# A change to a kernel

A Trainium2 kernel in Tile. Each change is traced through the code before it is run; then its result is given, and at the end why.

## The inputs

From the reference program:

~~~python
D_MODEL = 1024
BATCH = 1
SEQ = 512
DEPTH = 1
MIX_WIDTH = D_MODEL
CONV_WIDTH = MIX_WIDTH // 2
FFT_WIDTH = MIX_WIDTH - CONV_WIDTH
GROUP_DIM = 64
CONV_HEADS = CONV_WIDTH // GROUP_DIM
FFT_GROUPS = FFT_WIDTH // GROUP_DIM
IN_PROJ_WIDTH = 3 * CONV_WIDTH + FFT_WIDTH
CONV_K = 3
MEM_LEN = 256
XATTN_HEADS = 4
XATTN_HEAD_DIM = D_MODEL // XATTN_HEADS
N_EXPERTS = 32
TOP_K = 4
D_EXPERT = D_MODEL
SWIGLU_LIMIT = 7.0
SWIGLU_ALPHA = 1.702
ROW_BLOCK = 128
EPS = 1e-5
CHUNK = 64
QBLK = 128
MIX_WIDTH_2 = D_MODEL
DIFF_QK_DIM = 64
DIFF_V_DIM = 2 * DIFF_QK_DIM
DIFF_HEADS = (MIX_WIDTH_2 // 2) // DIFF_V_DIM
SB_DIM = 64
SB_HEADS = (MIX_WIDTH_2 // 2) // SB_DIM
NUM_BUCKETS = 32
MAX_DISTANCE = 128
D_FF = ((8 * D_MODEL + 3 * 256 - 1) // (3 * 256)) * 256
EPS_2 = 1e-6
DIFF_Q_COLS = DIFF_HEADS * 2 * DIFF_QK_DIM
DIFF_V_COLS = DIFF_HEADS * DIFF_V_DIM
SB_COLS = SB_HEADS * SB_DIM
IN_COLS = 2 * DIFF_Q_COLS + DIFF_V_COLS + 3 * SB_COLS
_drawn_inputs = setup_inputs
def setup_inputs(seed=0):
    out = dict(first_inputs(seed))
    for name, value in second_inputs(seed + 1).items():
        if name != "x":
            out[name + "_2"] = value
    return out
def setup_inputs(seed=0):
    import zlib
    import numpy as np
    out = dict(_drawn_inputs(seed))
    spreads = {}
    factors = {'norm_xattn': 5.584,
     'norm_mem': 3.624,
     'b_gate_up': 5.017,
     'b_down': 4.83,
     'lambda_q1_2': 7.143,
     'lambda_k1_2': 6.05,
     'lambda_q2_2': 181.504,
     'diff_out_norm_w_2': 2.798,
     'norm_ffn': 3.097,
     'b_router': 4.413,
     'lambda_k2_2': 64.0,
     'sb_out_norm_w_2': 3.622,
     'norm2_w_2': 2.748}
    for name, (base, spread) in spreads.items():
        noise = np.random.default_rng([zlib.crc32(name.encode()), seed]).standard_normal(out[name].shape)
        drawn = base * np.exp(spread * noise) if base else spread * noise
        out[name] = __import__('jax').numpy.asarray(drawn.astype(out[name].dtype))
    for name, factor in factors.items():
        out[name] = (out[name] * factor).astype(out[name].dtype)
    return out
~~~

## The kernel

This version passes the check below. Parts that the changes do not touch are left out, as marked.

~~~python
import math
from contextlib import ExitStack
import numpy as np
import concourse.bass as bass
import concourse.tile as tile
from concourse import mybir
from concourse.masks import make_identity
from concourse._compat import with_exitstack
F32 = mybir.dt.float32
F32R = mybir.dt.float32r
F16 = mybir.dt.float16
BF = mybir.dt.bfloat16
# ... lines 13 to 16 left out
P = 128
S = 512
D = 1024
NT = S // P
# ... lines 21 to 24 left out
EPS_2 = 1e-6
NEG = -1.0e30
# ... lines 27 to 30 left out
K = 4
# ... lines 32 to 41 left out
(C_MIX, C_CONV, C_FFT, C_XATT, C_MEM, C_TAPS, C_N1, C_N2, C_SB, C_DIFF, C_Q, C_K, C_FFN,
 C_FIN, N_ROWS) = (0, 8, 12, 16, 24, 32, 44, 52, 60, 61, 62, 63, 64, 72, 80)
def shape_constants():
    t = np.arange(S)
    a = 2 * np.pi * (np.outer(t, t) % S) / S
    seq = np.stack([np.cos(a), -np.sin(a)]) / math.sqrt(S)
# ... lines 48 to 61 left out
def block_kernel(ctx: ExitStack, tc: tile.TileContext, a: dict, out: bass.AP, start="mix", stop="tail"):
    nc = tc.nc
    ctx.enter_context(tc.manual_schedule())
    const = ctx.enter_context(tc.tile_pool(name="const", bufs=1))
    keep = ctx.enter_context(tc.tile_pool(name="keep", bufs=1))
    rawp = ctx.enter_context(tc.tile_pool(name="rawp", bufs=RAW))
    hlp = ctx.enter_context(tc.tile_pool(name="hlp", bufs=2))
    dram = ctx.enter_context(tc.tile_pool(name="dram", bufs=1, space=bass.MemoryType.DRAM))
    psp = ctx.enter_context(tc.tile_pool(name="psp", bufs=8, space=bass.MemoryType.PSUM))
    def bank(dt=F32):
        return psp.tile([P, 512], dt, tag="b", name="b")
    def cols(w, c, n=256):
        return w.rearrange("(k p) f -> p k f", p=P)[:, :, c * n:(c + 1) * n]
    stream = []
    w_in = a["w_in"][0]
# ... lines 77 to 82 stand in the diff
        wide[len(stream)] = j
        stream.append(ap)
    phases = ["mix", "moe", "tail"]
    run = phases[phases.index(start):phases.index(stop) + 1]
    if "mix" in run:
        for c in range(4):
            add(f"k{c}", cols(a["w_k"][0], c))
        for n, c in (("u0", 6), ("c0", 2), ("v0", 4), ("b0", 0), ("c1", 3), ("v1", 5), ("u1", 7), ("b1", 1)):
            add(n, cols(w_in, c))
# ... lines 92 to 110 left out
                        add((e - 1, "dn", k), dn[:, 2 * k:2 * k + 2, :], j)
                        j += 1
    if "tail" in run:
        w2 = a["w_in_2"][0]
        for u in range(2):
            for n, base in (("sq", 6), ("sk", 8), ("sv", 10)):
                add((n, u), cols(w2, base + u))
        for u in range(2):
# ... lines 119 to 124 stand in the diff
            for c in fs:
                add(("fg", c), cols(a["w_gate_2"][0], c))
                add(("fu", c), cols(a["w_up_2"][0], c))
            k0, k1 = 2 * fs[0], 2 * fs[-1] + 2
            for half in range(2):
                for c, k in enumerate(range(k0, k1, 4)):
                    add(("fd", part, half, c), wd[:, k:min(k + 4, k1), half * 512:half * 512 + 512])
    raws, parts = {}, {}
    state = {"load": 0, "split": 0, "use": 0, "held": None}
# ... lines 134 to 139 stand in the diff
            i = state["load"]
            key = raw_pool(i)
            waiting = sum(raw_pool(q) == key for q in raws)
            if key and key not in pools or waiting == (RAW2 if key else RAW):
                return
            ap = stream[i]
            r = (pools[key] if key else rawp).tile(list(ap.shape), F32, tag="raw", name="raw")
            nc.sync.dma_start(r, ap)
            raws[i] = r
            state["load"] += 1
    def split_to(n):
        while state["split"] < min(n, len(stream)):
            i = state["split"]
            key = hl_pool(i)
            first = max(state["use"] - 1, 0) if state["held"] is None else state["held"]
# ... lines 155 to 165 stand in the diff
            state["split"] += 1
            load_to(i + 1 + RAW + RAW2)
    def chunk(name):
        i = plan[name]
        assert i == state["use"], (name, i, state)
        state["use"] += 1
        split_to(i + 4)
        return parts.pop(i)
    def mm3(ps, terms, first=True, last=True):
# ... lines 175 to 179 left out
    def evac(ps, hi, lo, gain=None):
        if gain is None:
            nc.scalar.activation(hi, ps, AF.Copy)
            nc.vector.tensor_tensor(lo, ps, hi.bitcast(F32), ALU.subtract)
        else:
            nc.scalar.activation(hi, ps, AF.Copy, scale=gain)
            nc.vector.scalar_tensor_tensor(lo, ps, gain, hi.bitcast(F32), ALU.mult, ALU.subtract)
    h3d = dram.tile([S, D], F32, name="h3d")
    yd = dram.tile([S, K, D], F32, name="yd")
    btab = dram.tile([4, 640], F32, name="btab")
# ... lines 190 to 199 left out
    lam = const.tile([P, 4], F32, name="lam")
    gq = const.tile([P, 2], F32, name="gq")
    gn1 = const.tile([P, 8], F32, name="gn1")
    mo = ExitStack()
    const = mo.enter_context(tc.tile_pool(name="mconst", bufs=1))
# ... lines 205 to 209 left out
    before = const.tile([P, P], BF, name="before")
# ... lines 211 to 221 left out
    def column_constants(vrow):
# ... lines 223 to 229 left out
        for name, r in (("sb_out_norm_w_2", C_SB), ("q_norm_w_2", C_Q), ("k_norm_w_2", C_K)):
            for j in range(2):
                nc.scalar.dma_start(vrow[r:r + 1, 64 * j:64 * j + 64], a[name])
        ps = bank()
# ... lines 234 to 238 left out
    def col(c):
        return vcol[:, c:c + 1]
    def slot(shape, dt=F32R):
        return pools["slots"].tile(shape, dt, tag="s", name="s")
    def hl8(n):
        r = []
        for j in range(n // 4):
            h, l = slot([P, 4, 512]), slot([P, 4, 512])
            r += [(h[:, k, :], l[:, k, :]) for k in range(4)]
        return r
    def rows(v, n):
        return bass.AP(tensor=v.tensor, offset=v.offset, ap=[[0, P], [1, n]])
    def power(t):
        nc.gpsimd.tensor_tensor(t, t, mhalf[:, :t.shape[-1]], ALU.pow)
    def rstd(ssq, n, eps, out):
        nc.vector.tensor_scalar(out, ssq, 1.0 / n, eps, ALU.mult, ALU.add)
        power(out)
    def flip(src, n, dt, dst, gain=None):
        ps = bank()
        for i in range(n):
            nc.tensor.transpose(ps[:, i * P:(i + 1) * P], src[:, i, dt * P:(dt + 1) * P], ident)
        evac(ps[:, :n * P], *dst, gain)
    def spread(r, n, pool, tag):
        ps = bank()
# ... lines 263 to 267 left out
    def proj_T(name, src, n=512, late=None, tick=None):
        h, l = chunk(name)
        r = [bank(), bank()]
        for k0, k1 in ((0, 4), (4, 8)) if late is None else ((0, 6), (6, 8)):
            if k0 == 6:
                late()
# ... lines 274 to 279 left out
    def proj_N(name, src, n, tick=None):
        h, l = chunk(name)
        for tt in range(n // 2):
            ps = bank().rearrange("p (t c) -> p t c", t=2)
# ... lines 284 to 288 left out
            yield ps
    class Residual:
# ... lines 291 to 294 left out
        def grown(self, c, i):
            j = self.pool.tile([P, 256], F32, tag="junk", name="junk", bufs=1)
            nc.scalar.activation(j, x[:, i, c * 256:(c + 1) * 256], AF.Square, accum_out=self.ss[:, i, c:c + 1])
        def visit_to(self, c):
            while len(self.done) < min(c, 4):
# ... lines 300 to 302 left out
                self.done.append(n)
        def rstd(self, eps):
            r = self.pool.tile([P, NT], F32, tag="rs" + self.tag, name="r", bufs=1)
            nc.vector.tensor_reduce(r, self.ss, AX, ALU.add)
            rstd(r, D, eps, r)
            return r
# ... lines 309 to 312 left out
    def tail_constants(tmp):
        nc.vector.tensor_copy(idb, ident)
        nc.gpsimd.memset(neg, 0.0)
        nc.gpsimd.affine_select(out=neg, in_=neg, pattern=[[-1, P]], compare_op=ALU.is_gt, fill=NEG, base=0,
# ... lines 317 to 323 left out
        for q in range(2):
            nc.vector.scalar_tensor_tensor(lv[:, 2 * q, :], lv[:, 2 * q, :], 1.0, lv[:, 2 * q + 1, :], ALU.mult,
                                           ALU.mult, accum_out=lam[:, q:q + 1])
        nc.scalar.activation(lam[:, 0:2], lam[:, 0:2], AF.Exp)
        nc.vector.memset(lam[:, 2:3], 1.0)
        nc.vector.scalar_tensor_tensor(lam[:, 3:4], lam[:, 1:2], -LAMBDA_INIT, lam[:, 0:1], ALU.add, ALU.subtract)
        nc.vector.tensor_scalar(gq[:, 0:1], col(C_Q), 0.125, None, ALU.mult)
        nc.vector.tensor_scalar(gq[:, 1:2], col(C_DIFF), 1.0 - LAMBDA_INIT, None, ALU.mult)
# ... lines 332 to 337 left out
        for c0, c1 in ((0, 512), (512, 640)):
            ps = bank()
            nc.tensor.matmul(ps[:4, :c1 - c0], rb, bo[:, c0:c1], start=True, stop=True)
            nc.vector.tensor_copy(bs[:, c0:c1], ps[:4, :c1 - c0])
        nc.gpsimd.dma_start(btab, bs)
    def mixing():
        pre = ExitStack()
        pools["slots"] = pre.enter_context(tc.tile_pool(name="b8", bufs=13))
        sc = pre.enter_context(tc.tile_pool(name="sc", bufs=2))
        def wide2(nm, bufs=4):
            return sc.tile([P, 512], F32, tag="t2", name=nm, bufs=bufs)
        rm = sc.tile([P, NM], F32, tag="rm", name="rm", bufs=1)
        mem = slot([P, NM, D], F32)
# ... lines 351 to 356 left out
        column_constants(slot([N_ROWS, P], F32))
        router_constants()
        if "tail" in run:
            t_ = [slot([P, 4, 512], F32) for _ in range(2)]
            pieces = [t_[0][:, 0, 0:256].rearrange("p (a b) -> p a b", b=64), t_[0][:32, 0, 256:260],
                      t_[0].rearrange("p a b -> p (a b)")[:32, 512:1152], t_[1].rearrange("p a b -> p (a b)")[:4, 0:640]]
            tail_constants(lambda shape: pieces.pop(0))
        rm2 = sc.tile([P, NM, 2], F32, tag="rm2", name="rm2", bufs=1)
        mh, ml = slot([P, ND, M]), slot([P, ND, M])
        memT = [(mh[:, k, :], ml[:, k, :]) for k in range(ND)]
        for i in range(NM):
            for h in range(2):
                j = wide2("sq")
                nc.scalar.activation(j, mem[:, i, h * 512:h * 512 + 512], AF.Square,
                                     accum_out=rm2[:, i, h:h + 1])
        for dt in range(ND):
            flip(mem, NM, dt, memT[dt], col(C_MEM + dt))
        nc.vector.tensor_reduce(rm, rm2, AX, ALU.add)
        rstd(rm, D, EPS, rm)
        def scaled(ps, r, hi, lo):
            t = wide2("sc")[:, :ps.shape[-1]]
            nc.vector.tensor_tensor(t, ps, r, ALU.mult)
            nc.scalar.activation(hi, t, AF.Copy)
            nc.vector.tensor_tensor(lo, t, hi.bitcast(F32), ALU.subtract)
        kh, kl = slot([P, ND, M]), slot([P, ND, M])
# ... lines 382 to 385 left out
        for c in range(4):
# ... lines 387 to 391 left out
            if c == 1:
                for i in range(NT):
                    for h in range(2):
                        j = wide2("sq")
                        nc.scalar.activation(j, x[:, i, h * 512:h * 512 + 512], AF.Square,
                                             accum_out=r02[:, i, h:h + 1])
                nc.vector.tensor_reduce(r0, r02, AX, ALU.add)
                rstd(r0, D, EPS, r0)
            if c > 0:
                for dt in range(3 * c - 3, min(3 * c, ND)):
                    flip(x, NT, dt, hT[dt], col(C_MIX + dt))
        rb = spread(r0, NT, sc, "rb")
        rb2 = sc.tile([P, S], F32, tag="rb2", name="rb2", bufs=1)
# ... lines 405 to 413 left out
        def u_half(c):
            t = slot([P, 2, 2, S])
# ... lines 416 to 418 left out
        def channel_dft(c, u):
            h, l = slot([P, NT, 2, 256]), slot([P, NT, 2, 256])
            ab.append((h, l))
            for j in range(2):
                for tt in range(2):
                    ps = bank().rearrange("p (t c) -> p t c", t=2)
# ... lines 425 to 428 left out
                    evac(ps, h[:, t, j, :], l[:, t, j, :])
        def square(t, which):
            q = wide2("sq")
# ... lines 432 to 437 left out
        def token_rstd(which):
            ps = bank()
# ... lines 440 to 442 left out
            rstd(ps[:, :NT], 512, EPS, r)
            return r
        def conv_half(c):
            cg = []
            for ps in proj_T(f"c{c}", hT):
                t = sc.tile([P, 512], F32, tag="cg", name="cg")
                nc.vector.tensor_tensor(t, ps, rb2, ALU.mult)
                cg.append(t)
            yield
            for j, ps in enumerate(proj_T(f"v{c}", hT)):
# ... lines 453 to 457 left out
                nc.vector.tensor_scalar(t, cv[:, 0:512], col(k), None, ALU.mult)
                nc.vector.scalar_tensor_tensor(t, cv[:, 1:513], col(k + 4), t, ALU.mult, ALU.add)
                nc.vector.scalar_tensor_tensor(t, cv[:, 2:514], col(k + 8), t, ALU.mult, ALU.add)
                nc.gpsimd.tensor_tensor(t, t, rb, ALU.mult)
            yield
            if not yT:
                yT.update(enumerate(hl8(4)))
            for j, ps in enumerate(proj_T(f"b{c}", hT)):
# ... lines 466 to 469 left out
                evac(t, yT[ct][0], yT[ct][1], col(C_CONV + ct))
        g0, g1 = conv_half(0), conv_half(1)
        u = u_half(0)
        next(g0)
        channel_dft(0, u)
        next(g0)
        next(g0, None)
        next(g1)
        next(g1)
        u = u_half(1)
        next(g1, None)
        channel_dft(1, u)
        yT.update((4 + k, v) for k, v in enumerate(hl8(4)))
        yps = [bank() for _ in range(4)]
        for q in range(2):
            h, l = chunk(f"dft{q}")
            s = slice(q * P, (q + 1) * P)
            for ct in range(4):
                mm3(yps[ct], [(*(t[:, i, ct % 2, s] for t in ab[ct // 2]), h[:, i, :], l[:, i, :])
                              for i in range(NT)], q == 0, q == 1)
                if q == 1:
                    square(yps[ct], "f")
                    evac(yps[ct], *yT[4 + ct], col(C_FFT + ct))
# ... lines 493 to 522 left out
        def q_chunk(c, late=None):
# ... lines 524 to 622 left out
    def router_visits(room):
        lg.append(bank())
        waiting = []
        def product():
            dt, h, l = waiting.pop(0)
            nc.tensor.matmul(lg[0], ws[:, dt, :], h, start=(dt == 0), stop=False)
            nc.tensor.matmul(lg[0], ws[:, dt, :], l, start=False, stop=(dt == ND - 1))
        def visit(dt):
# ... lines 631 to 635 left out
            waiting.append((dt, h, l))
            if dt == ND - 1:
                while waiting:
                    product()
        return visit
    def moe():
        me = ExitStack()
        pools["raw"] = me.enter_context(tc.tile_pool(name="raw2", bufs=RAW2))
        pools["hl"] = me.enter_context(tc.tile_pool(name="hl2", bufs=2))
# ... lines 645 to 652 left out
        rp = rt.enter_context(tc.tile_pool(name="rp", bufs=1))
# ... lines 654 to 657 left out
        ps = bank()
# ... lines 659 to 687 left out
        pos = bank()[:, :(NT + 1) * NE].rearrange("p (i e) -> p i e", e=NE)
# ... lines 689 to 693 left out
        def mark(pe, one=None):
            if one is None:
# ... lines 696 to 699 left out
        def slots(one, te, res):
            ps = bank()[:, :4].rearrange("p (e c) -> p e c", c=4)
# ... lines 702 to 708 left out
        def gather(t, idx):
            nc.gpsimd.indirect_dma_start(out=t, out_offset=None, in_=h3d[:, :],
                                         in_offset=bass.IndirectOffsetOnAxis(ap=idx, axis=0),
                                         bounds_check=S - 1, oob_is_err=False)
        def scatter(t, idx):
            nc.gpsimd.indirect_dma_start(out=yd[:, :, :].rearrange("t k d -> (t k) d"),
                                         out_offset=bass.IndirectOffsetOnAxis(ap=idx, axis=0),
                                         in_=t, in_offset=None, bounds_check=K * S - 1, oob_is_err=False)
# ... lines 717 to 722 left out
        for e in range(2):
            slots(mark(pm[:, :, e:e + 1]), tab[:, :, e, :], idx[:, e:e + 1, :])
# ... lines 725 to 729 left out
        nc.vector.reciprocal(gs, gs)
# ... lines 731 to 752 left out
        pr = rp.tile([P, NT, K, NE], F32, name="pr")
        nc.vector.tensor_tensor(pr, oh, gate[:, :, :, None].to_broadcast([P, NT, K, NE]), ALU.mult)
        nc.vector.tensor_reduce(gd[:, :, 0, :], pr.rearrange("p i k e -> p i e k"), AX, ALU.add)
        for q in (1, 2):
            nc.gpsimd.tensor_copy(gd[:, :, q, :], gd[:, :, 0, :])
        ps = bank()
# ... lines 759 to 778 left out
        def turn(t):
            h = m2.tile([P, ND, P], F32R, tag="xh", name="xh")
            l = m2.tile([P, ND, P], F32R, tag="xl", name="xl")
            for q in range(2):
                ps = bank().rearrange("p (k t) -> p k t", t=P)
# ... lines 784 to 786 left out
                evac(ps, h[:, 4 * q:4 * q + 4, :], l[:, 4 * q:4 * q + 4, :])
            return h, l
        def up(xt, half, se, get):
            xh, xl = xt
            ps = [bank(), bank()]
# ... lines 792 to 794 left out
            for k in range(2):
                for s in range(2):
                    wh, wl = get(half, k, s)
                    for kk in range(4):
                        q = 4 * k + kk
                        nc.tensor.matmul(ps[s], xh[:, q, :], wh[:, kk, :], start=False, stop=False)
                        nc.tensor.matmul(ps[s], xl[:, q, :], wh[:, kk, :], start=False, stop=False)
                    for kk in range(4):
                        q = 4 * k + kk
                        nc.tensor.matmul(ps[s], xh[:, q, :], wl[:, kk, :], start=False, stop=(q == ND - 1))
# ... lines 805 to 813 left out
        def act_T(u):
            ps = bank()
# ... lines 816 to 819 left out
            evac(ps.rearrange("p (k t) -> p k t", t=P), h, l)
            return h, l
        def down(ps, at, half, get):
            ah, al = at
            for k in range(2):
                wh, wl = get(2 * half + k)
                for kk in range(2):
                    q = 2 * k + kk
                    first, last = half == 0 and q == 0, half == 1 and q == 3
                    for s in range(2):
                        c = slice(s * 512, s * 512 + 512)
                        nc.tensor.matmul(ps[s], ah[:, q, :], wh[:, kk, c], start=first, stop=False)
                        nc.tensor.matmul(ps[s], al[:, q, :], wh[:, kk, c], start=False, stop=False)
                    for s in range(2):
                        c = slice(s * 512, s * 512 + 512)
                        nc.tensor.matmul(ps[s], ah[:, q, :], wl[:, kk, c], start=False, stop=last)
        def finish(a0, u1, get, step=lambda: None):
            a1 = act_T(u1)
            pd = [bank(), bank()]
# ... lines 839 to 848 left out
        with tc.For_i(0, over) as j:
            e = nc.values_load(ovi[0:1, bass.ds(j, 1)], min_val=0, max_val=NE - 1)
            with tc.tile_pool(name="ov", bufs=1) as ov:
                pe = ov.tile([P, NT], F32, name="pe")
                nc.vector.tensor_copy(pe, pm[:, :, bass.ds(e, 1)].rearrange("p i e -> p (i e)"))
                o = ov.tile([P, 1], F32, name="o")
                nc.vector.tensor_copy(o, ovf[:, bass.ds(j, 1)])
                nc.vector.tensor_scalar(pe, pe, o, None, ALU.subtract)
                te = ov.tile([P, NT, 1, 4], F16, name="te")
                nc.vector.tensor_copy(te, tab[:, :, bass.ds(e, 1), :])
                se = ov.tile([2 * NE, 1], F32R, name="se")
                nc.vector.tensor_copy(se, sel[:, bass.ds(e, 1)].bitcast(F32))
                ix = ov.tile([P, 1, 2], I32, name="ix")
                slots(mark(pe[:, :, None]), te[:, :, 0, :], ix)
# ... lines 863 to 866 left out
                def fetch(w, k, n, c, m):
                    h = pools["hl"].tile([P, n, m], F32R, tag="hi", name="wh")
                    l = pools["hl"].tile([P, n, m], F32R, tag="lo", name="wl")
                    for q in range(0, n, n // 2):
                        r = ov.tile([P, n // 2, m], F32, tag="raw", name="raw")
                        nc.sync.dma_start(r, w.rearrange("e (k p) f -> p (e k) f", p=P)
                                          [:, bass.ds(e * ND + (k + q), n // 2), c:c + m])
# ... lines 874 to 881 left out
        def fold_bias():
            for i in range(NT):
                for s in range(2):
                    c = slice(s * 512, s * 512 + 512)
                    ps = bank()
# ... lines 887 to 890 left out
        def ask(n):
            for i, k in back[:n]:
                t = pools["raw"].tile([P, 2, D], F32, tag="raw", name="yt")
                nc.sync.dma_start(t, yd[i * P:(i + 1) * P, k:k + 2, :])
                coming.extend((t[:, q, :], i, k + q) for q in range(2))
# ... lines 896 to 904 left out
        def add_back(n):
            for _ in range(n):
                t, i, k = coming.pop(0)
# ... lines 908 to 910 left out
        def rows_of(pd):
            yh = m2.tile([P, D], F32R, tag="xh", name="yh")
            yl = m2.tile([P, D], F32R, tag="xl", name="yl")
            for s in range(2):
                c = slice(s * 512, s * 512 + 512)
                evac(pd[s], yh[:, c], yl[:, c])
            return yh, yl
        def deliver(ys, e, turned, step):
            yh, yl = ys
            for s in range(2):
                c = slice(s * 512, s * 512 + 512)
                for i in range(NT):
                    ps = bank()
                    t = slice(i * P, (i + 1) * P)
                    nc.tensor.matmul(ps, turned[:, t], yh[:, c], start=True, stop=False)
                    nc.tensor.matmul(ps, turned[:, t], yl[:, c], start=False, stop=True)
# ... lines 927 to 929 left out
        def turn_marks(e):
            one = mark(pm[:, :, e:e + 1], m2.tile([P, 512], F32, tag="g", name="one").rearrange("p (i t) -> p i t", t=P))
            ps = bank()
            for i in range(NT):
                nc.tensor.transpose(ps[:, i * P:(i + 1) * P], one[:, i, :], ident)
            t = m1.tile([P, S], F32R, tag="turned", name="turned")
# ... lines 936 to 939 left out
        for e in range(NE + 1):
# ... lines 941 to 946 left out
            if last is not None:
                a0, u1, f = last
                if f in LATE:
                    turned = turn_marks(f)
# ... lines 951 to 953 left out
                if f in LATE:
                    ys = rows_of(pd)
                else:
                    send(pd, idx[:, f, 1:2])
            if e < NE:
                if ahead is not None:
                    slots(ahead, tab[:, :, e + 2, :], idx[:, e + 2:e + 3, :])
# ... lines 961 to 963 left out
                if last is not None and f in LATE:
                    deliver(ys, f, turned, nothing)
# ... lines 966 to 970 left out
        deliver(ys, f, turned, lambda: add_back(1) if coming else None)
        pools.pop("raw")
        pools.pop("hl")
        me.close()
        mo.close()
    def tail():
        te = ExitStack()
        pools["slots"] = te.enter_context(tc.tile_pool(name="t8", bufs=12))
        sc = te.enter_context(tc.tile_pool(name="ts", bufs=2))
        nfb = slot([P, D], F32)
# ... lines 981 to 983 left out
        for s in range(2):
            c = slice(s * 512, s * 512 + 512)
            for i in range(NT):
                j = sc.tile([P, S], F32, tag="om", name="j", bufs=3)
                nc.scalar.activation(j, x[:, i, c], AF.Square, accum_out=ss[:, 0, i, s:s + 1])
# ... lines 989 to 992 left out
        rr = sc.tile([P, 4, NT], F32, tag="rr", name="rr", bufs=1)
        def norms():
            for dt in (6, 7):
                flip(x, NT, dt, hT[dt], gn1[:, dt:dt + 1])
            for s in range(2):
                c = slice(s * 512, s * 512 + 512)
                for i in range(NT):
                    nc.vector.tensor_tensor(x[:, i, c], x[:, i, c], nfb[:, c], ALU.mult)
                    j = sc.tile([P, S], F32, tag="om", name="j", bufs=3)
                    nc.scalar.activation(j, x[:, i, c], AF.Square, accum_out=ss[:, 1, i, s:s + 1])
            ms = sc.tile([P, 2, NT], F32, tag="ms", name="ms", bufs=1)
            nc.vector.tensor_reduce(ms, ss, AX, ALU.add)
            r1 = rr[:, 0, :]
            rstd(ms[:, 0, :], D, EPS, r1)
            nc.vector.tensor_tensor(rr[:, 1, :], r1, r1, ALU.mult)
            nc.vector.tensor_tensor(rr[:, 1, :], rr[:, 1, :], ms[:, 1, :], ALU.mult)
            rstd(rr[:, 1, :], D, EPS_2, rr[:, 1, :])
            nc.vector.tensor_tensor(rr[:, 2, :], r1, rr[:, 1, :], ALU.mult)
# ... lines 1011 to 1018 stand in the diff
        def tick():
            if side:
                try:
                    next(side[0])
                except StopIteration:
                    side.pop(0)
        def drain():
            while side:
                tick()
        def parts2(name, late=None):
            t = None
            r = proj_T(name, hT, late=late, tick=tick)
            t = slot([P, 2, 2, S])
            return r, t
        def values(name):
            t = slot([P, 2, NT, 256])
            for tt, ps in enumerate(proj_N(name, hT, NT, tick)):
                for q in range(2):
                    i = 2 * tt + q
                    evac(ps[:, q, :], t[:, 0, i, :], t[:, 1, i, :], rp_[:, i:i + 1])
            return t
        off = (0, 512, 896, 1152, 1280)
        def turn_weights(at):
            ah = sc.tile([P, 1280], F32R, tag="ath", name="ath", bufs=1)
            al = sc.tile([P, 1280], F32R, tag="atl", name="atl", bufs=1)
            for s in range(NT):
                ps = bank()
                for i in range(s, NT):
                    nc.tensor.transpose(ps[:, i * P:(i + 1) * P], at[i][:, s * P:(s + 1) * P], ident)
                evac(ps[:, s * P:], ah[:, off[s]:off[s + 1]], al[:, off[s]:off[s + 1]])
            return ah, al
        def weigh(w, v, c):
            ah, al = w
            py = bank()
            for s in range(NT):
                o = py[:, s * P:]
                va, vb = v[:, 0, s, c:c + P], v[:, 1, s, c:c + P]
                w = slice(off[s], off[s + 1])
                nc.tensor.matmul(o, va, ah[:, w], start=(s == 0), stop=False)
                nc.tensor.matmul(o, va, al[:, w], start=False, stop=False)
# ... lines 1059 to 1084 stand in the diff
            pq, q = parts2(("sq", u), late)
            for j in range(2):
                evac(pq[j], q[:, 0, j, :], q[:, 1, j, :], 0.125)
            pk, k = parts2(("sk", u))
            if u == 0:
                rb.append(spread(rp_, NT, sc, "rbc"))
                nc.vector.tensor_scalar(rn, rp_, -1.0, None, ALU.mult)
            for j in range(2):
                t = sc.tile([P, S], F32, tag="om", name="t", bufs=3)
# ... lines 1094 to 1100 stand in the diff
                c = slice(64 * hh, 64 * hh + 64)
                at = []
                first = bank()
                for blocks in ((0, 1), (2,), (3,)):
                    pss = []
                    for i in blocks:
                        w, wp = width(i)
                        t = slice(i * P, (i + 1) * P)
                        ps = first[:, 256 * i:256 * i + 256] if i < 2 else bank()
                        mm3(ps[:, :wp], [(q[c, 0, j, t], q[c, 1, j, t], k[c, 0, j, :wp], k[c, 1, j, :wp])], True, False)
                        nc.tensor.matmul(ps[:, w - P:w], idb, neg, start=False, stop=True)
                        pss.append((i, w, ps))
                    for i, w, ps in pss:
                        b = sc.tile([P, w], F32, tag=f"at{i}", name="be")
                        o = sc.tile([P, w], F32, tag="om", name="om", bufs=3)
                        nc.scalar.activation(o, ps[:, :w], AF.Sigmoid, scale=rn[:, i:i + 1])
                        nc.scalar.activation(b, ps[:, :w], AF.Sigmoid, scale=rp_[:, i:i + 1])
                        nc.vector.tensor_tensor_scan(o[:, ::-1], o[:, ::-1], o[:, ::-1], 1.0, ALU.mult, ALU.bypass)
                        nc.vector.tensor_tensor(b[:, :w - 1], b[:, :w - 1], o[:, 1:w], ALU.mult)
                        at.append(b)
                return at
            def av(h, wts, y, sq):
                j, hh = divmod(h, 2)
                c = slice(64 * hh, 64 * hh + 64)
                py = weigh(wts, v[0], j * P)
# ... lines 1126 to 1160 stand in the diff
            g = []
            for tt, ps in enumerate(proj_N(name, hT, NT, tick)):
                pg = ps.rearrange("p t (g d) -> p (t g) d", d=64)
                sq = sc.tile([P, 8, 64], F32, tag="om", name="gsq", bufs=3)
                nc.scalar.activation(sq, pg, AF.Square)
                r = sc.tile([P, 8], F32, tag="gr", name="gr")
                nc.vector.tensor_reduce(r, sq, AX, ALU.add)
                for q in range(2):
                    i = 2 * tt + q
                    nc.vector.tensor_scalar(r[:, 4 * q:4 * q + 4], r[:, 4 * q:4 * q + 4], 1.0 / 64,
                                            rr[:, 3, i:i + 1], ALU.mult, ALU.add)
                power(r)
# ... lines 1173 to 1177 left out
                g.append(n)
            def turn():
                t = slot([P, 2, 2, S])
                for j in range(2):
                    ps = bank()
                    for i in range(NT):
                        nc.tensor.transpose(ps[:, i * P:(i + 1) * P], g[i // 2][:, i % 2, j * P:(j + 1) * P], ident)
                    evac(ps, t[:, 0, j, :], t[:, 1, j, :], gain)
# ... lines 1186 to 1223 stand in the diff
                                sc.tile([P, w], F32, tag="om", name="e", bufs=3)
                            nc.vector.tensor_tensor_reduce(out=e, in0=pss[i, c][:, :w], in1=bias[:, j, 0:w][:, ::-1],
# ... lines 1226 to 1268 stand in the diff
        stick(0, norms)
        stick(1)
        diff(0)
        diff(1)
        h2T = []
        rsd = Residual(sc, "z", lambda dt: flip(x, NT, dt, h2T[dt], col(C_N2 + dt)))
        late_k = (2, 3)
        early = [k for k in (4, 5, 6, 7, 0, 1, 2, 3) if k not in late_k]
        open_ = []
        def o2(w, ps, ks, i, first, last_):
            t = slice(i * P, (i + 1) * P)
            h, l = w
            mm3(ps[i // 2][:, i % 2, :], [(mixT[k][0][:, t], mixT[k][1][:, t], h[:, k, :], l[:, k, :]) for k in ks],
# ... lines 1282 to 1289 left out
        for c in range(2):
            w = chunk(("o2", c))
            state["held"] = plan[("o2", 0)]
            ps = [bank().rearrange("p (t c) -> p t c", t=2) for _ in range(2)]
            for i in range(NT):
                o2(w, ps, early, i, i % 2 == 0, False)
                tick()
            open_.append((w, ps))
        drain()
        for c, (w, ps) in enumerate(open_):
            for i in range(NT):
                o2(w, ps, late_k, i, False, i % 2 == 1)
            grow(c, ps)
        state["held"] = None
        h2T.extend(hl8(8))
        for c in range(2, 4):
            w = chunk(("o2", c))
            ps = [bank().rearrange("p (t c) -> p t c", t=2) for _ in range(2)]
            for i in range(NT):
                o2(w, ps, early + list(late_k), i, True, True)
# ... lines 1310 to 1313 left out
        for part, fs in enumerate(FF):
            actT = []
            slots_ = []
            for c in fs:
                g = []
                for ps in proj_T(("fg", c), h2T, late=(lambda: rsd.visit_to(4)) if c == 0 else None):
                    if rb is None:
                        rb = spread(rsd.rstd(EPS_2), NT, sc, "rbc")
                    t = sc.tile([P, S], F32, tag="om", name="fg", bufs=3)
# ... lines 1323 to 1325 left out
                    g.append(t)
                for j, ps in enumerate(proj_T(("fu", c), h2T)):
                    nc.vector.scalar_tensor_tensor(g[j], g[j], ALPHA, ps, ALU.mult, ALU.mult)
                    if len(actT) % 4 == 0:
                        slots_ = [slot([P, 4, S]), slot([P, 4, S])]
                    q = len(actT) % 4
                    actT.append((slots_[0][:, q, :], slots_[1][:, q, :]))
                    evac(g[j], *actT[-1])
            nf = len(actT)
            for half in range(2):
                s = slice(half * 512, half * 512 + 512)
                ps = [bank() for _ in range(NT)]
                for c in range((nf + 3) // 4):
                    h, l = chunk(("fd", part, half, c))
# ... lines 1340 to 1344 left out
                for i in range(NT):
                    nc.vector.tensor_tensor(x[:, i, s], ps[i], x[:, i, s], ALU.add)
                    if part == 1:
# ... lines 1348 to 1351 left out
    else:
# ... lines 1353 to 1355 left out
        with tc.tile_pool(name="setup", bufs=1) as setup:
# ... lines 1357 to 1359 left out
    if "moe" in run:
        if "mix" not in run:
            router_constants()
            with tc.tile_pool(name="sx", bufs=2) as sx:
# ... lines 1364 to 1369 left out
                rv = Residual(sx, "t", router_visits(lambda: sx.tile([P, 2, S], F32R, tag="rv", name="rv", bufs=4)))
# ... lines 1371 to 1375 left out
                rstd(r3, D, EPS, r3)
        moe()
    if "tail" in run:
        if "mix" not in run:
            with tc.tile_pool(name="tc", bufs=1) as tp:
                tail_constants(lambda shape: tp.tile(shape, F32, name="c%d" % len(shape) + str(shape[-1])))
# ... lines 1382 to 1385 left out
def kernel(**inputs):
# ... lines 1387 to 1393 left out
    for name, value in {**inputs, **shape_constants()}.items():
        v = _np.ascontiguousarray(value)
        arrays[f"in_{name}_dram"] = v
        args[name] = nc.dram_tensor(f"in_{name}_dram", v.shape, _mybir.dt.from_np(v.dtype), kind="ExternalInput").ap()
# ... lines 1398 to 1402 left out
~~~

## The check

Each version is built for the chip and then run in the instruction-level simulator with its race detector on. The run must end, and the outputs must be finite and agree with the reference within bounds. A version can fail by a data race, a semaphore race, a deadlock, NaN or inf, wrong values, a read of memory that it has not written, or a refusal by the build. The simulator fills memory that was never written with NaN and refuses most reads of bytes that still belong to an earlier tile. Tile gives a tile its slot at its first write; tiles of one tag take their slots in the order in which the code first writes them, while other ready work may be reordered; a deadlock over slots is found when the kernel is built.

## Change 1, to the kernel above

~~~diff
--- before.py
+++ after.py
@@ -77,6 +77,7 @@
     w_gu, w_dn = a["w_gate_up"][0], a["w_down"][0]
     plan = {}
     wide = {}
+    home = set()
     pools = {}
     def add(name, ap, j=None):
         plan[name] = len(stream)
@@ -119,6 +120,8 @@
             for n, base in (("dq", 0), ("dk", 2), ("dv", 4)):
                 add((n, u), cols(w2, base + u))
         for c in range(4):
+            if c > 1:
+                home.add(len(stream))
             add(("o2", c), cols(a["w_out_2"][0], c))
         wd = a["w_down_2"][0].rearrange("(k p) f -> p k f", p=P)
         for part, fs in enumerate(FF):
@@ -134,6 +137,8 @@
     def raw_pool(i):
         return "raw" if wide[i] is not None and wide[i] % (RAW + RAW2) >= RAW else None
     def hl_pool(i):
+        if i in home:
+            return "slots"
         return "hl" if wide[i] is not None and wide[i] % 4 >= 2 else None
     def load_to(n):
         while state["load"] < min(n, len(stream)):
@@ -155,11 +160,13 @@
             busy = sum(hl_pool(q) == key for q in range(first, i))
             if key and key not in pools or busy == 2:
                 return
+            if key == "slots" and state["use"] <= plan["o2", 0]:
+                return
             load_to(i + 1)
             pool = pools[key] if key else hlp
             r = raws.pop(i)
-            h = pool.tile(list(r.shape), F32R, tag="hi", name="wh")
-            l = pool.tile(list(r.shape), F32R, tag="lo", name="wl")
+            h = pool.tile(list(r.shape), F32R, tag="s" if key == "slots" else "hi", name="wh")
+            l = pool.tile(list(r.shape), F32R, tag="s" if key == "slots" else "lo", name="wl")
             nc.scalar.activation(h, r, AF.Copy)
             nc.vector.tensor_tensor(l, r, h.bitcast(F32), ALU.subtract)
             parts[i] = (h, l)
@@ -1011,8 +1018,6 @@
             nc.vector.tensor_tensor(rr[:, 3, :], rr[:, 2, :], rr[:, 2, :], ALU.mult)
             nc.vector.reciprocal(rr[:, 3, :], rr[:, 3, :])
             nc.vector.tensor_scalar(rr[:, 3, :], rr[:, 3, :], EPS_2, None, ALU.mult)
-            for i in range(NT):
-                nc.vector.tensor_scalar(x[:, i, :], x[:, i, :], rr[:, 0, i:i + 1], None, ALU.mult)
         rp_ = rr[:, 2, :]
         rn = sc.tile([P, NT], F32, tag="rn", name="rn", bufs=1)
         side = []
@@ -1059,26 +1064,37 @@
                 nc.tensor.matmul(o, vb, ah[:, w], start=False, stop=(s == NT - 1))
             return py
         mixT = [None] * ND
-        def head_norm(y, sq, n, gain, k, out_):
+        def head_norm(y, sq, n, gain, k, room, eps=None):
             m = P // n
             ps = bank()
             for i in range(NT):
                 nc.tensor.matmul(ps[:, m * i:m * i + m], sq[:, i * P:(i + 1) * P], halves if m == 2 else ones,
                                  start=True, stop=True)
             r = sc.tile([P, 8], F32, tag="hr", name="hr")
-            rstd(ps[:, :m * NT], n, EPS_2, r[:, :m * NT])
-            yield
+            if eps is None:
+                rstd(ps[:, :m * NT], n, EPS_2, r[:, :m * NT])
+            else:
+                nc.vector.scalar_tensor_tensor(r[:, :NT], ps[:, :NT], 1.0 / n, eps, ALU.mult, ALU.add)
+                power(r[:, :NT])
             t = r[:, 0:NT, None].to_broadcast([P, NT, P])
             if m == 2:
                 t = sc.tile([P, NT, P], F32, tag="ysq", name="t", bufs=1)
-                nc.gpsimd.tensor_copy(t.rearrange("p i (m n) -> p (i m) n", m=m),
+                nc.vector.tensor_copy(t.rearrange("p i (m n) -> p (i m) n", m=m),
                                       r[:, :, None].to_broadcast([P, m * NT, n]))
+            yield
             ps = bank()
             for i in range(NT):
                 nc.tensor.transpose(ps[:, i * P:(i + 1) * P], t[:, i, :], ident)
             nc.vector.scalar_tensor_tensor(y, y, gain, ps, ALU.mult, ALU.mult)
-            evac(y, *out_)
-            mixT[k] = out_
+            mixT[k] = room()
+            evac(y, *mixT[k])
+        def outs():
+            t = []
+            def room(j):
+                if not t:
+                    t.append(slot([P, 2, 2, S]))
+                return t[0][:, 0, j, :], t[0][:, 1, j, :]
+            return room
         def width(i):
             return P * (i + 1), max(256, P * (i + 1))
         def stick(u, late=None):
@@ -1094,7 +1110,9 @@
                 nc.vector.tensor_tensor(t, pk[j], rb[0], ALU.mult)
                 nc.scalar.activation(k[:, 0, j, :], t, AF.Copy)
                 nc.vector.tensor_tensor(k[:, 1, j, :], t, k[:, 0, j, :].bitcast(F32), ALU.subtract)
-            drain()
+            if u == 0:
+                for i in range(NT):
+                    nc.gpsimd.tensor_scalar(x[:, i, :], x[:, i, :], rr[:, 0, i:i + 1], None, ALU.mult)
             v = []
             def z(h):
                 j, hh = divmod(h, 2)
@@ -1126,35 +1144,46 @@
                 nc.scalar.activation(sq[c], py[c], AF.Square)
                 nc.scalar.activation(y[c], py[c], AF.Copy)
             def heads():
-                out_ = slot([P, 2, 2, S])
-                ys = [(sc.tile([P, S], F32, tag="y", name="y"), sc.tile([P, S], F32, tag="ysq", name="ysq", bufs=1))
-                      for _ in range(1)]
-                at = {0: z(0)}
+                room = outs()
+                at, w, ys, n = {}, {}, {}, {}
+                def turned(h):
+                    w[h] = turn_weights(at.pop(h))
+                def weighed(h):
+                    j = h // 2
+                    if h % 2 == 0:
+                        ys[j] = (sc.tile([P, S], F32, tag="y", name="y"),
+                                 sc.tile([P, S], F32, tag="ysq", name="ysq", bufs=1))
+                    av(h, w.pop(h), *ys[j])
+                    if h % 2 == 1:
+                        n[j] = head_norm(*ys[j], 64, col(C_SB), 4 + 2 * u + j, lambda: room(j))
+                        next(n[j])
+                at[0] = z(0)
                 yield
                 at[1] = z(1)
                 yield
-                w = turn_weights(at.pop(0))
-                yield
-                for h in range(4):
-                    j = h // 2
-                    while not v:
-                        yield
-                    if h == 2:
-                        ys.append((sc.tile([P, S], F32, tag="y", name="y"),
-                                   sc.tile([P, S], F32, tag="ysq", name="ysq", bufs=1)))
-                    av(h, w, *ys[j])
-                    if h + 2 < 4:
-                        at[h + 2] = z(h + 2)
+                turned(0)
+                at[2] = z(2)
+                yield
+                while not v:
                     yield
-                    if h < 3:
-                        w = turn_weights(at.pop(h + 1))
-                    if h % 2 == 1:
-                        n = head_norm(*ys[j], 64, col(C_SB), 4 + 2 * u + j, (out_[:, 0, j, :], out_[:, 1, j, :]))
-                        next(n)
-                        yield
-                        next(n, None)
-                    elif h < 3:
-                        yield
+                weighed(0)
+                yield
+                turned(1)
+                at[3] = z(3)
+                yield
+                weighed(1)
+                yield
+                turned(2)
+                yield
+                next(n[0], None)
+                weighed(2)
+                yield
+                turned(3)
+                yield
+                weighed(3)
+                yield
+                yield
+                next(n[1], None)
             side.append(heads())
             v.append(values(("sv", u)))
         def normed(name, gain, between=None):
@@ -1186,38 +1215,51 @@
                 return t
             return turn
         def diff(u):
-            bias = sc.tile([P, 2, 512], F32, tag="bias", name="bias", bufs=1)
-            for h in range(2):
-                nc.gpsimd.dma_start(bias[:, h, :], bass.AP(tensor=btab.tensor,
-                                                           offset=btab.offset + (2 * u + h) * 640,
-                                                           ap=[[1, P], [1, 512]]))
-            nc.gpsimd.memset(bias[0:64, :, 0:64], NEG)
             qs = normed(("dq", u), gq[:, 0:1])
             qq = []
             k = normed(("dk", u), col(C_K), lambda: qq.append(qs()))
             q = qq[0]
-            drain()
             v = []
             def heads():
+                bias = sc.tile([P, 2, 512], F32, tag="bias", name="bias", bufs=1)
+                for h in range(2):
+                    nc.gpsimd.dma_start(bias[:, h, :], bass.AP(tensor=btab.tensor,
+                                                               offset=btab.offset + (2 * u + h) * 640,
+                                                               ap=[[1, P], [1, 512]]))
+                nc.gpsimd.memset(bias[0:64, :, 0:64], NEG)
                 kk = k()
                 yield
-                out_ = slot([P, 2, 2, S])
-                at = {}
-                def part(j, blocks):
+                room = outs()
+                at, w, ys, n = {}, {}, {}, {}
+                sums = sc.tile([P, 2, 2, NT], F32, tag="sums", name="sums")
+                eps = sc.tile([P, 2, NT], F32, tag="eps", name="eps")
+                late = []
+                def weigh_second(j, i, e0, e1):
+                    m = sc.tile([P, 1], F32, tag="dr", name="dr", bufs=4)
+                    nc.vector.reciprocal(m, sums[:, j, 1, i:i + 1])
+                    nc.vector.scalar_tensor_tensor(m, m, lam[:, 3:4], sums[:, j, 0, i:i + 1], ALU.mult, ALU.mult)
+                    nc.vector.scalar_tensor_tensor(e0, e1, m, e0, ALU.mult, ALU.add)
+                    if i == NT - 1:
+                        nc.vector.scalar_tensor_tensor(eps[:, j, :], sums[:, j, 0, :], EPS_2, sums[:, j, 0, :],
+                                                       ALU.mult, ALU.mult)
+                def flush():
+                    while late:
+                        weigh_second(*late.pop(0))
+                def part(j, *blocks):
                     pss = {}
-                    if 0 in blocks:
-                        both = [bank(), bank()]
+                    both = [bank(), bank()] if 0 in blocks else None
                     for i in blocks:
                         w, wp = width(i)
                         t = slice(i * P, (i + 1) * P)
                         for c in range(2):
                             r = slice(64 * c, 64 * c + 64)
-                            ps = both[c][:, 256 * i:256 * i + 256] if i < 2 else bank()
+                            ps = both[c][:, 256 * i:256 * i + 256] if both else bank()
                             mm3(ps[:, :wp], [(q[r, 0, j, t], q[r, 1, j, t], kk[r, 0, j, :wp], kk[r, 1, j, :wp])])
                             pss[i, c] = ps
+                    new = []
                     for i in blocks:
                         w, wp = width(i)
-                        m = sc.tile([P, 6], F32, tag="dm", name="dm", bufs=4)
+                        m = sc.tile([P, 2], F32, tag="dm", name="dm", bufs=4)
                         pr = []
                         for c in range(2):
                             e = sc.tile([P, w], F32, tag=f"at{i}", name="e") if c == 0 else \
@@ -1226,43 +1268,54 @@
                                                            scale=1.0, scalar=-3.0e38, op0=ALU.add, op1=ALU.max,
                                                            accum_out=m[:, c:c + 1])
                             pr.append(e)
-                        nc.vector.tensor_scalar(m[:, 0:2], m[:, 0:2], -1.0, None, ALU.mult)
+                        nc.vector.tensor_scalar(m, m, -1.0, None, ALU.mult)
                         for c in range(2):
                             nc.scalar.activation(pr[c], pr[c], AF.Exp, bias=m[:, c:c + 1],
-                                                 accum_out=m[:, 2 + c:3 + c])
-                        nc.vector.reciprocal(m[:, 4:6], m[:, 2:4])
-                        nc.vector.tensor_tensor(m[:, 4:6], m[:, 4:6], lam[:, 2:4], ALU.mult)
-                        nc.vector.tensor_scalar(pr[1], pr[1], m[:, 5:6], None, ALU.mult)
-                        nc.vector.scalar_tensor_tensor(pr[0], pr[0], m[:, 4:5], pr[1], ALU.mult, ALU.add)
+                                                 accum_out=sums[:, j, c, i:i + 1])
+                        new.append((j, i, *pr))
                         at.setdefault(j, []).append(pr[0])
-                part(0, (0, 1))
-                part(0, (2,))
-                yield
-                part(0, (3,))
-                part(1, (0, 1))
-                yield
-                while not v:
-                    yield
-                n = None
-                for j in range(2):
-                    w = turn_weights(at.pop(j))
-                    if j == 0:
-                        part(1, (2,))
-                    if n:
-                        next(n, None)
-                    yield
-                    py = weigh(w, v[0], j * P)
+                    flush()
+                    late.extend(new)
+                def turned(j):
+                    w[j] = turn_weights(at.pop(j))
+                def weighed(j):
+                    py = weigh(w.pop(j), v[0], j * P)
                     y = sc.tile([P, S], F32, tag="y", name="y")
                     sq = sc.tile([P, S], F32, tag="ysq", name="ysq", bufs=1)
                     nc.scalar.activation(sq, py, AF.Square)
                     nc.scalar.activation(y, py, AF.Copy)
-                    if j == 0:
-                        part(1, (3,))
+                    ys[j] = y, sq
+                def normed_(j):
+                    n[j] = head_norm(*ys[j], P, gq[:, 1:2], 2 * u + j, lambda: room(j), eps[:, j, :])
+                    next(n[j])
+                part(0, 0, 1)
+                yield
+                part(0, 2)
+                yield
+                part(0, 3)
+                yield
+                part(1, 0, 1)
+                yield
+                while not v:
                     yield
-                    n = head_norm(y, sq, P, gq[:, 1:2], 2 * u + j, (out_[:, 0, j, :], out_[:, 1, j, :]))
-                    next(n)
-                    yield
-                next(n, None)
+                turned(0)
+                part(1, 2)
+                yield
+                weighed(0)
+                part(1, 3)
+                yield
+                normed_(0)
+                flush()
+                yield
+                turned(1)
+                yield
+                weighed(1)
+                yield
+                normed_(1)
+                next(n[0], None)
+                yield
+                yield
+                next(n[1], None)
             side.append(heads())
             v.append(values(("dv", u)))
         rb = []
~~~

### Trace

1. The hunks in order.
 - `home = set()`: Python state only.
 - `home.add(len(stream))` marks the stream indices of `("o2", 2)` and `("o2", 3)`.
 - `hl_pool` returns "slots" for those two.
 - `split_to` gains a gate on `state["use"]`, and the hi and lo tiles of those chunks take tag "s".
 - `norms` loses the scaling of `x`.
 - `head_norm` gains `room` and `eps`, moves its yield, and copies on VectorE instead of GpSimd. `outs` allocates the result slot late.
 - `stick` loses `drain()`, gains a GpSimd scaling of `x`, and has its `heads` rewritten.
 - `diff` loses `drain()`. Its `bias` moves into `heads`. New tiles are `sums`, `eps`, and `dr` (bufs 4). The softmax weights are applied later, and only to the second map.

2. Does an o2 chunk fit a slot? `cols` gives [128, 8, 256], so 8 KiB per partition. `slot([P, 4, 512])` and `slot([P, 2, 2, S])` are also 8 KiB. The slot size does not grow.

3. When are the two chunks split? `chunk(("dv", 1))` leaves `use` equal to `plan["o2", 0]`, and `split_to` returns at `busy == 2` for o2 1, before it comes to o2 2. `chunk(("o2", 0))` makes `use` one larger and calls `split_to(i + 4)`, which covers o2 0 to 3. `pools["slots"]` is then the tail's 12-slot pool. The busy counts are 0 and 1, so both chunks are made there.
 At `chunk(("o2", 1))` the next entry is `("fg", ...)` with key None. `held` is o2 0, so busy is 2 and it returns. At `chunk(("o2", 2))` `held` is None and `first` is o2 2, so busy is 0. The hlp pair that o2 0 and 1 held has its last readers, the `late_k` products, already in the code.

4. Slots at `chunk(("o2", 0))`: `mixT` of stick 0, stick 1 and diff 0 is 3. q, k and v of diff 1 are 3. The new chunks are 4. That is 10, and hT (4 slots) has had its last read in `("dv", 1)`. The drain calls `room`, making 11. Then `hl8(8)` wants 4, when q, k and v are finished: 4 mixT + 4 chunk + 4 h2T = 12. Exactly 12 exist, and the actT slots come after the o2 products. No cycle.

5. The removed drains: can earlier heads outlive their phase? Stick yields 11 times, so it takes 12 resumptions, plus any spent waiting on `v`. Diff yields 12 times, so 13. The ticks inside `proj_T` and `proj_N` stand in lines left out (274 to 279, 284 to 288), so the margin cannot be counted. `tick` always resumes `side[0]`, so heads never interleave with each other. If diff 0 were unfinished at o2, `mixT[0]` would still be None; that cannot be settled from printed lines.
 Slots for an overlap of one phase: hT 4 + stick 0's q, k, v 3 + mixT 1 + new q and k 2 is 10, with v 11. At diff 1: hT 4 + mixT 3 + diff 0's three + the new q is 11, and v makes 12. The new kk is made only after diff 0's heads end, which frees its three. This fits for an overlap of one phase.

6. `x` scaling: it moves from `norms` to after the `("sk", 0)` projection. Its operand `rr[:, 0, :]` is written in `norms`, which runs as `late` inside `("sq", 0)`. The flips of dt 6 and 7 and the squares read unscaled `x` earlier, and the next printed use is the o2 growth. All operands are SBUF, so the Trainium skill's rule that GpSimd cannot reach PSUM is kept.

7. `head_norm` with `eps`: `scalar_tensor_tensor(r, ps, 1.0 / n, eps, ...)` has one PSUM input and one SBUF input. The Trainium skill's PSUM page allows at most one PSUM tensor input to VectorE. `power` then works on SBUF `r[:, :NT]`. In the m = 2 path all 8 columns of `r` are written by `rstd` before the copy reads them.

8. Single-buffer tag "ysq" in stick. `weighed(0)` takes it for sq. `weighed(1)` finishes sq, and `head_norm` reads it by matmul before t takes the slot. t is read at `next(n[0], None)`, which stands before `weighed(2)` takes the next one. For j = 1 the final `next(n[1], None)` comes before any other head. "ath"/"atl" alternate turned 0, weighed 0, turned 1, and so on: never two live. "y" (2) holds y0 and y1. Tags `at0` to `at3` hold two: z(0), z(1), then `turned(0)` before z(2) and `turned(1)` before z(3).

9. Diff's "om" tag, bufs=3, now holds e1 past a yield. `part(0, 0, 1)` makes 2. `part(0, 2)` makes the third, then flush frees two. `part(0, 3)`: 1 old + 1 new. `part(1, 0, 1)`: 1 old + 2 new = 3. `part(1, 2)`: 2 old + 1 new = 3. `part(1, 3)`: 2. While two are deferred, `normed` of the next phase takes `gsq`, one at a time, with its reduction issued at once: 3. Lines 1173 to 1177 are left out, so any further "om" use there is not visible.

10. Are the deferred weights applied before use? `(0, 3)` is flushed in `part(1, 0, 1)`, before `turned(0)`. `(1, 3)` is flushed next to `normed_(0)`, before `turned(1)`. `eps[:, j, :]` is written when i = 3 is handled, by which time all four columns of `sums[:, j, 0, :]` have been written by Exp's accumulator. Both writes precede `normed_(j)`.

11. Arithmetic: old weights are e0/s0 + lam3·e1/s1, since `lam[:, 2:3]` is 1. New ones are e0 + e1·(lam3·s0/s1), which is s0 times the old. The mean square then scales by s0², and the epsilon is `(s0 * EPS_2) * s0`, so the normalised result is equal. Token i·128 + p is partition p, column i both in `ps` and in `eps`. The lost scale cancels.

12. PSUM: o2's open accumulators hold 4 of 8 banks across ticks, and a part takes 2. `both` serves blocks 0 and 1 at columns 0 and 256. The bank is cleared by a new group only after the previous half's products are complete. That accords with the Trainium skill's `has_written` rule, under which cleared bits keep the data.

13. `bias` (bufs=1) is now allocated when a head starts, after the previous diff's parts. Its DMA, the memset and the readers are all tile accesses that Tile orders. Closures bind j as a parameter or local, so `room(j)` names the right half. Added SBUF is a few small tiles; the total cannot be formed.

14. Weighing. The riskiest new access is the o2 hi/lo tiles in "slots", closed by the count of exactly 12. Buffers, single-slot tags, algebra and operand rules all close. What stays open is the tick count in unprinted lines, which would show at build as a None in `mixT` or a slot cycle. The forecast is a pass.

Verdict before the run: it passes the check (chance of passing: 82 in 100).

### Result

The version passed the check.

## Why change 1 passed

A near version deadlocked:

~~~text
DeadlockException: Deadlock detected!
Tile bias_15133 (needed by I-15134, InstDMACopy from kernel.py::1220) is waiting for a slot of tag 'bias' (without tag= or offset=, a tile's tag is its name) of pool 'ts' (bufs=1); all of that tag's slots are held by bias_14470.
Tile raw_15403 (needed by I-15404, InstDMACopy from kernel.py::152) is waiting for a slot of tag 'raw' (without tag= or offset=, a tile's tag is its name) of pool 'rawp' (bufs=2); all of that tag's slots are held by raw_14946, raw_15141.
[cut]
~~~

From that version to this one:

~~~diff
--- before.py
+++ after.py
@@ -1216,10 +1216,4 @@
             return turn
         def diff(u):
-            bias = sc.tile([P, 2, 512], F32, tag="bias", name="bias", bufs=1)
-            for h in range(2):
-                nc.gpsimd.dma_start(bias[:, h, :], bass.AP(tensor=btab.tensor,
-                                                           offset=btab.offset + (2 * u + h) * 640,
-                                                           ap=[[1, P], [1, 512]]))
-            nc.gpsimd.memset(bias[0:64, :, 0:64], NEG)
             qs = normed(("dq", u), gq[:, 0:1])
             qq = []
@@ -1228,4 +1222,10 @@
             v = []
             def heads():
+                bias = sc.tile([P, 2, 512], F32, tag="bias", name="bias", bufs=1)
+                for h in range(2):
+                    nc.gpsimd.dma_start(bias[:, h, :], bass.AP(tensor=btab.tensor,
+                                                               offset=btab.offset + (2 * u + h) * 640,
+                                                               ap=[[1, P], [1, 512]]))
+                nc.gpsimd.memset(bias[0:64, :, 0:64], NEG)
                 kk = k()
                 yield
~~~

The removed `drain()` calls likely make this the weak spot. In `diff(u)`, `part(1, 2)` and `part(1, 3)` of the first diff run only when `diff(1)` is already projecting. Those parts read the first `bias`, and tag "bias" has `bufs=1`.

In the near version the allocation and its DMA stood before `normed(("dq", u), ...)`. So `bias_15133` was first written, in code order, ahead of the last readers of `bias_14470`. The message names exactly that pair, and the DMA at I-15134.

The rest of the cycle is likely this: the Pool queue waits at that DMA, the `power` calls of `normed` queue behind it, and PSUM banks and raw tiles (`raw_14946` and `raw_15141`, for which `raw_15403` waits) stay held, so the remaining parts cannot run. The message is cut and does not print this.

This version allocates `bias` inside `heads()`. `tick` resumes only `side[0]` and pops it at `StopIteration`, so the second `bias` is written after every read of the first has been issued. Rule, from the code and the message: a one-slot tile's next first write is safe after its predecessor's last reader; placed earlier, it deadlocks if that reader needs work queued behind the write.

The earlier kernel also allocated `bias` first, and its `while not v:` left `part(1, (2,))` and `part(1, (3,))` of the first diff after the second `bias`; it passed, so that order alone does not deadlock. There `drain()` emptied the previous heads before the new ones were appended, so likely fewer readers were left over, and they ran before work that waits on the Pool queue.

On a chip. No chip run of this version is shown, and a pass in the simulator leaves that open.

The trace in hindsight. The forecast was right. Step 13 decided it, with step 5's "`tick` always resumes `side[0]`": together they put the second `bias` after the first diff's parts. Step 13 closed it mainly by access ordering and did not spell out the deadlock that an early allocation gives; the final step ranked the o2 tiles in "slots" as riskiest instead.

11 and 12 yields, 12 slots, busy counts 0, 1 and 2, three "om" tiles and the s0 scaling all hold.

Steps 5 and 9 rested partly on left-out lines: the ticks within the projections, and any further "om" use in `normed`. The pass settles for this build and run that no None in `mixT` and no slot cycle follows.

To carry over. When a drain between phases is removed and generators carry work over, check each `bufs=1` tile: its next first write should stand, in code order, after the last reader in the earlier generator.
